# A change to a kernel

A Trainium2 kernel in raw Bass for eight cores. Each change is traced through the code before it is run; then its result is given, and at the end why.

## The inputs

From the reference program:

~~~python
D_MODEL = 1024
BATCH = 1
SEQ = 512
DEPTH = 2
D_MIX = D_MODEL
GLA_HEADS = 4
GLA_DK = 64
GLA_DV = 128
GLA_WIDTH = GLA_HEADS * GLA_DV
GLA_KEY_WIDTH = GLA_HEADS * GLA_DK
GLA_GATE_RANK = 16
GLA_GATE_TEMP = 16.0
GLA_CHUNK = 64
MLA_HEADS = 4
MLA_NOPE = 128
MLA_ROPE = 64
MLA_QK = MLA_NOPE + MLA_ROPE
MLA_DV = 128
MLA_WIDTH = MLA_HEADS * MLA_DV
MLA_Q_RANK = 256
MLA_KV_RANK = 128
ROPE_THETA = 10000.0
Q_BLOCK = 128
EPS = 1e-6
IN_SPLITS = (GLA_KEY_WIDTH, GLA_KEY_WIDTH, GLA_WIDTH, GLA_GATE_RANK, GLA_WIDTH,
             MLA_Q_RANK, MLA_KV_RANK, MLA_ROPE, MLA_WIDTH)
D_IN = sum(IN_SPLITS)
DEPTH_2 = 1
HEAD_DIM = 64
DIL_GROUPS = ((128, 1), (512, 4), (2048, 16))
N_GROUPS = 3
HEADS_PER_GROUP = 4
N_ATTN_HEADS = N_GROUPS * HEADS_PER_GROUP
ATTN_W = N_ATTN_HEADS * HEAD_DIM
ATTN_OUT_W = HEADS_PER_GROUP * HEAD_DIM
BLK = 128
SGU_CHUNK = 128
SGU_GROUPS = 4
SGU_W = 512
SGU_GROUP_W = SGU_W // SGU_GROUPS
N_BRANCH = 2
MEM_LEN = 256
MEM_HEADS = 4
def setup_inputs(seed=0):
    out = dict(first_inputs(seed))
    for name, value in second_inputs(seed + 1).items():
        if name != "x":
            out[name + "_2"] = value
    return out
def setup_inputs(seed=0):
    import zlib
    import numpy as np
    out = dict(_drawn_inputs(seed))
    spreads = {}
    factors = {'b_gla_gate': 8.0,
     'gla_norm_g': 4.099,
     'mla_q_norm_g': 8.0,
     'mla_kv_norm_g': 8.0,
     'q_head_g': 8.0,
     'k_head_g': 8.0,
     'g_mix_2': 6.139,
     'b_gate_2': 3.853,
     'g_sgu_2': 8.0,
     'g_cross_2': 8.0,
     'g_mem_2': 8.0,
     'g_ffn_2': 11.857}
    for name, (base, spread) in spreads.items():
        noise = np.random.default_rng([zlib.crc32(name.encode()), seed]).standard_normal(out[name].shape)
        drawn = base * np.exp(spread * noise) if base else spread * noise
        out[name] = __import__('jax').numpy.asarray(drawn.astype(out[name].dtype))
    for name, factor in factors.items():
        out[name] = (out[name] * factor).astype(out[name].dtype)
    return out
~~~

## The kernel

This version passes the check below. Parts that the changes do not touch are left out, as marked.

~~~python
from contextlib import ExitStack
import numpy as np
import concourse.bass as bass
from concourse import mybir
ALU = mybir.AluOpType
ACT = mybir.ActivationFunctionType
F32 = mybir.dt.float32
F32R = mybir.dt.float32r
I32 = mybir.dt.int32
U32 = mybir.dt.uint32
AX_X = mybir.AxisListType.X
N_CORES = 8
P = 128
S = 512
D = 1024
T = S // P
DK = D // P
KB = 1024
EPS = 1e-6
NEG = -3.0e38
PAD_SCORE = -1.0e30
DEPTH = 2
GH, GDK, GDV, GCH = 4, 64, 128, 64
NCH = S // GCH
MH, NOPE, ROPE, MDV = 4, 128, 64, 128
QK = NOPE + ROPE
QR_RANK, KV_RANK = 256, 128
COL_QK, COL_V, COL_LR, COL_GG, COL_C, COL_MG = 0, 512, 1024, 1040, 1552, 2000
C_W = QR_RANK + KV_RANK + ROPE
RANK = 16
# ... lines 31 to 33 left out
OWN_ROWS = slice(P - OWN, P)
# ... lines 35 to 46 left out
FFN = FF // FFW
STAGES = 4
HRING = 6
# ... lines 50 to 52 left out
LAST_SLOTS = 8
TEMP_SLOTS = 3
FFN_SLOTS = 4
# ... lines 56 to 59 left out
UNIT = 1024
# ... lines 61 to 64 left out
LOOK_DVE_OWN = 4
# ... lines 66 to 91 left out
    units, blocks = [], {}
    def stream(key, pieces, row0, k_tiles, n, per=2):
        ids = []
        for k0 in range(0, k_tiles, per):
# ... lines 96 to 98 left out
        blocks[key] = ids
# ... lines 100 to 152 left out
        self.known, self.value = known, {}
        self.marks, self.readers, self.bank, self.units = {}, {}, {}, {}
    def add(self, sem, key, by=1):
        self.value[sem] = self.value.get(sem, 0) + by
        self.marks[key] = (sem, self.value[sem])
# ... lines 158 to 160 left out
        self.counts, self.sems, self.engine = counts, sems, engine
        self.seen, self.last = {}, (None, 0)
    def wait_ge(self, sem, value):
        if value > self.seen.get(id(sem), 0):
            self.engine.wait_ge(sem, value)
            self.seen[id(sem)] = value
    def mark(self, sem, *key, frees=None, by=1):
        name, value = self.counts.add(sem, (sem,) + key, by)
        self.last = (self.sems[name], value)
        if frees is not None:
            self.counts.readers.setdefault(frees, []).append(self.counts.marks[(sem,) + key])
        return by
    def raises(self, key, frees=None):
        return self.sems[key[0]], self.mark(*key, frees=frees)
def program(nc, ctx, known, a, out):
    c = Counts(known)
    sems = {name: ctx.enter_context(nc.semaphore(name)) for name in SEMAPHORES}
    def done(*key):
        if known is None:
            return None, 0
        name, value = known.marks[key]
        return sems[name], value
    def at(*key):
        return done(*key)[1]
    def sb(name, shape, dt=F32):
        return ctx.enter_context(nc.sbuf_tensor(name, shape, dt))
    ident = sb("ident", [P, P])
# ... lines 188 to 191 left out
    w_hi = sb("w_hi", [P, HRING, UNIT], F32R)
    w_lo = sb("w_lo", [P, HRING, UNIT], F32R)
# ... lines 194 to 202 left out
    st = sb("st", [P, 640])
# ... lines 204 to 210 left out
    def place(name, shape, at, dt=F32):
# ... lines 212 to 220 left out
    a_hi, a_lo = a_hl[:, 0], a_hl[:, 1]
    xn = place("xn", [P, T, D], 0)
# ... lines 223 to 302 left out
    psum = ctx.enter_context(nc.psum_tensor("psum", [P, 8, 512], F32))
    SS, RS, RV, RT = 0, 32, 64, 128
    DEN, NMX, RD = 160, 200, 240
    MX2, LSE, AL, SUM2, SLOPE, HEAD_SHIFT = 280, 300, 320, 340, 350, 360
    MEM_SS, MEM_RS, SV_SS, SV_RS, OWN_SS, OWN_RS, OWN_REST = 370, 374, 378, 380, 382, 384, 386
    KPS, QS, RQ = 448, 464, 480
    HALF, TRG = 500, 512
    GLA_SS, GLA_RS = 400, 416
    def tile_columns(t):
        half_, odd = divmod(t, 2)
        return slice(half_ * 2 * P + odd, (half_ + 1) * 2 * P, 2)
    def x_tile(ap, t):
# ... lines 315 to 323 stand in the diff
        return ap.rearrange("p (i c) -> p i c", c=8)[:, :, 2:8]
    def by_six(ap):
        return ap[:, 0:KEPT].rearrange("p (i j) -> p i j", j=6)
    def needed_pieces(dst, src):
        to, six = dst.rearrange("p (t i q) -> p t i q", t=T, q=2), by_six(src).rearrange("p i j -> p j i")
        return [(to[:, 2:T, :, 0], six[:, 0:2, :]), (to[:, :, :, 1], six[:, 2:6, :])]
# ... lines 330 to 335 left out
    def unseen(l, i):
        first = mask_at[T] if (l, i) == (1, 1) else mask_at[i]
# ... lines 338 to 340 left out
    units, blocks = weight_units()
# ... lines 342 to 354 left out
    def unit_view(ring, u, kk, n):
        return ring[:, ring_row(u), 0:kk * n].rearrange("p (k n) -> p k n", k=kk)
# ... lines 357 to 367 left out
    IN_FFN = OLD + OLD_SLOTS
    FIRST = IN_FFN + FFN_SLOTS
    EARLY = FIRST + 1
    slot_sem.append(IN_FFN)
# ... lines 372 to 376 left out
    slots += [w_rings[:, s + half_, :] for part_ in (rows[0:HRING - OWN_RING], rows[HRING - OWN_RING:]) for half_ in (0, HRING)
              for s in part_]
    slot_sem += list(range(FIRST, FIRST + RING_SLOTS))
    first_own = blocks[("k2p",)][0][0]
    def last_of(*key):
        return blocks[key][-1][0]
    scored = ("psum_ready", "s", 1, MH - 1, T - 1)
# ... lines 384 to 390 stand in the diff
            (first_own - 4, MORE + 1, ("psum_ready", "go", 1, 1, 1), n_units),
            (first_own + 2, LATE + 1, ("psum_ready", "krT", 1, 1), last_of("v2p")),
            (first_own + 3, TEMP, ("psum_ready", "knT", 1, MH - 1), last_of("u")),
            (first_own + 4, MORE + 3, ("q_roped", 1), n_units),
            (first_own + 6, LATE + 3, scored, last_of("q2", 1)),
            (first_own + 7, LATE + 0, scored, n_units),
            (first_own + 8, MORE + 0, scored, n_units),
            (first_own + 9, LATE + 2, scored, last_of("v2p")),
            (first_own + 10, LATE + 4, scored, last_of("v2p")),
            (first_own + 11, TEMP + 1, scored, last_of("g", 1)),
            (first_own + 12, TEMP + 2, scored, last_of("g", 3)),
# ... lines 402 to 405 left out
    half_ = LAST_SLOTS // 2
# ... lines 407 to 428 left out
    def raw_view(u):
        kk, n, _ = units[u]
        return slots[slot_of[u]][:, 0:kk * n]
    by_vector = {u for l in range(DEPTH) for key in (("mg", l), ("wog", l, 0), ("wog", l, 1))
# ... lines 433 to 439 left out
    for i, (_, name, n) in enumerate(GAINS):
# ... lines 441 to 444 left out
    def gain(name, k):
        return gains[:, row[name] + k:row[name] + k + 1]
    def gains_of(name, n, k=0):
        return gains[:, row[name] + k:row[name] + k + n].unsqueeze(2).to_broadcast([P, n, OWN])
    def own_tiles(ps, n=4):
        return ps[:, 0:n * OWN].rearrange("p (k i) -> p k i", k=n)
    norms = [("norm", 0), ("norm", 1), "mix"]
# ... lines 452 to 456 left out
    def _(engine):
        pe = Engine(c, sems, engine)
        holder, count, done_units, ring = [None] * 8, [0], [0], list(range(8))
        def take(key):
            b = ring[count[0] % len(ring)]
            count[0] += 1
            if holder[b] is not None:
                for reader in (known.readers[holder[b]] if known else []):
                    pe.wait_ge(sems[reader[0]], reader[1])
            holder[b] = key
            c.bank[key] = b
            return psum[:, b, :]
        def skip(n):
            count[0] += n
        def ready(key):
            c.units[key] = done_units[0]
            return pe.mark("psum_ready", *key)
        def transposes(key, pieces, dst_n=P):
# ... lines 475 to 478 left out
            ins.then_inc(sems["psum_ready"], ready(key))
        def product(key, mode, outs, n, hi, lo, x_key=None, sel=token_tile, cols=slice(0, S), k0=0,
                    banks=None, final=True, needed=()):
            first = banks is None
            banks = banks or {}
            total = sum(kk for _, kk in blocks[key])
            k = 0
            for u, kk in blocks[key]:
                pe.wait_ge(*done("w_split", u))
                wh, wl = (unit_view(r, u, kk, n) for r in (w_hi, w_lo))
                for j in range(kk):
                    if x_key is not None:
                        pe.wait_ge(*done(*x_key, k0 + k))
                    for m in outs:
                        if m not in banks:
                            banks[m] = take(key + (m,))
                        if mode == "tok":
                            xh, xl = sel(hi[:, k0 + k, :], m), sel(lo[:, k0 + k, :], m)
                            pairs = [(xh, wh[:, j, :]), (xh, wl[:, j, :]), (xl, wh[:, j, :])]
                            ps = banks[m][:, 0:n]
                        else:
                            f = slice(m * P, min((m + 1) * P, n))
                            if m in needed:
                                xh, xl = needed_columns(hi[:, k0 + k, :]), needed_columns(lo[:, k0 + k, :])
                            else:
                                xh, xl = hi[:, k0 + k, cols], lo[:, k0 + k, cols]
                            pairs = [(wh[:, j, f], xh), (wh[:, j, f], xl), (wl[:, j, f], xh)]
                            ps = banks[m][0:f.stop - f.start, 0:cols.stop - cols.start]
                            if m in needed:
                                ps = by_six(banks[m][0:f.stop - f.start, :])
                        for i, (lhs, rhs) in enumerate(pairs):
                            ins = nc.tensor.matmul(ps, lhs, rhs, start=(first and k == 0 and i == 0),
                                                   stop=(final and k == total - 1 and i == 2))
                        last = k == total - 1
                        if last and m == outs[-1]:
                            done_units[0] += 1
                        if last:
                            ins.then_inc(sems["psum_ready"], ready(key + (m,)))
                    k += 1
                if k < total:
                    done_units[0] += 1
                    ins.then_inc(sems["w_used"], pe.mark("w_used"))
                c.marks[("w_used", u)] = c.marks[("w_used",) if k < total else ("psum_ready",) + key + (outs[-1],)]
            return banks
        def product_by_token(keys, tiles, hi, lo, x_key=None, k0=0):
            for t in tiles:
                for key in keys:
                    ps = take(key + (t,))
                    total = sum(kk for _, kk in blocks[key])
                    k = 0
                    for u, kk in blocks[key]:
                        pe.wait_ge(*done("w_split", u))
                        wh, wl = (unit_view(r, u, kk, 512) for r in (w_hi, w_lo))
                        for j in range(kk):
                            if x_key is not None:
                                pe.wait_ge(*done(*x_key, k0 + k))
                            xh, xl = (x_tile(s_[:, k0 + k, :], t) for s_ in (hi, lo))
                            nc.tensor.matmul(ps, xh, wh[:, j, :], start=(k == 0), stop=False)
                            nc.tensor.matmul(ps, xh, wl[:, j, :], start=False, stop=False)
                            ins = nc.tensor.matmul(ps, xl, wh[:, j, :], start=False, stop=(k == total - 1))
                            k += 1
                        if t == T - 1:
                            done_units[0] += 1
                            if k < total:
                                ins.then_inc(sems["w_used"], pe.mark("w_used"))
                                c.marks[("w_used", u)] = c.marks[("w_used",)]
                    ins.then_inc(sems["psum_ready"], ready(key + (t,)))
                    if t == T - 1:
                        c.marks[("w_used", u)] = c.marks[("psum_ready",) + key + (t,)]
        def norm_transposes(nm, tiles):
# ... lines 549 to 575 stand in the diff
            product(("qk", l), "feat", range(4), 512, a_hi, a_lo, needed=needed[0:2])
            pe.wait_ge(sems["lr_copied"], at("lr_copied", l))
            pe.wait_ge(sems["load_small"], at("load_small"))
            for m in range(2):
                ps = take(("logit", l, m))
                ins = nc.tensor.matmul(ps, gate_up[:, l, m * P:(m + 1) * P], lr_t[:, :], start=True, stop=True)
                ins.then_inc(sems["psum_ready"], ready(("logit", l, m)))
# ... lines 583 to 585 left out
            product(("gg", l), "feat", range(4), 512, a_hi, a_lo, needed=needed)
# ... lines 587 to 591 left out
            def gla_scores(tp):
                both = [take(("gs", l, tp, par)) for par in range(2)]
                for tt in range(2):
                    tok = slice((2 * tp + tt) * P, (2 * tp + tt + 1) * P)
                    for m in range(2):
                        for par in range(2):
# ... lines 598 to 600 left out
                            if (tt, m) == (1, 1):
                                ins.then_inc(sems["psum_ready"], ready(("gs", l, tp, par)))
# ... lines 603 to 615 left out
                    ins.then_inc(sems["psum_ready"], ready(("gu", l, tp, cc)))
# ... lines 617 to 639 left out
                                    ins.then_inc(sems["psum_ready"], ready(("go", l, tp, par)))
# ... lines 641 to 651 left out
            for b in range(2):
                product(("uq", l, b), "tok", range(t0, T), 2 * QK, ct_hi, ct_lo, x_key=("c_split", l),
                        sel=token_tile if l == 0 else query_tile)
# ... lines 655 to 675 left out
            def mla_scores(h):
                pe.wait_ge(sems["qkT"], at("qkT", l, "qr", h // 2))
                r = HALVES[h % 2]
                for tiles in (range(t0, 2), range(2, T)) if h == 0 else (range(t0, T),):
# ... lines 680 to 682 left out
                    for i, ps, n, tok in sums:
                        ins = nc.tensor.matmul(ps[:, 0:n], q_rt[r, h // 2, tok], k_rt[r, h // 2, 0:n],
                                               start=False, stop=True)
                        ins.then_inc(sems["psum_ready"], ready(("s", l, h, i)))
            def mla_turn(h):
                for i in range(t0, T):
                    pe.wait_ge(*done("probs", l, h, i))
# ... lines 690 to 692 left out
            def mla_out(h):
# ... lines 694 to 698 left out
                for j in range(T):
                    pe.wait_ge(*done("probs_t", l, h, j))
                    seen = slice((max(j, t0) - t0) * P, (T - t0) * P)
                    ins = nc.tensor.matmul(ps[:, seen], v_m[:, j, h, :], probs_t[:, j, seen],
                                           start=(j == 0), stop=(j == T - 1))
                ins.then_inc(sems["psum_ready"], ready(("pv", l, h)))
            mla_scores(0)
            for h in range(MH):
                if h + 1 < MH:
# ... lines 708 to 714 stand in the diff
            total = sum(kk for _, kk in blocks[key])
            k = 0
            for u, kk in blocks[key]:
                pe.wait_ge(*done("w_raw", u))
                raw = raw_view(u).rearrange("p (k n) -> p k n", k=kk)
                for j in range(kk):
                    pe.wait_ge(*done(*wait(k)))
                    ins = nc.tensor.matmul(ps[HALVES[j % 2], 0:n], lhs(k), raw[:, j, :], start=(first and k < 2),
                                           stop=(final and k >= total - 2), skip_group_check=True)
                    k += 1
                done_units[0] += 1
                if k < total:
                    ins.then_inc(sems["w_used"], pe.mark("w_used"))
                    c.marks[("w_used", u)] = c.marks[("w_used",)]
            ins.then_inc(sems["psum_ready"], ready(key))
            c.marks[("w_used", u)] = c.marks[("psum_ready",) + key]
        def turn(key, parts, by=fold):
            ps = take(("T",) + key)
            m = 0
            for part_, n in parts:
                pe.wait_ge(*done("staged", *part_))
# ... lines 736 to 739 left out
            ins.then_inc(sems["psum_ready"], ready(("T",) + key))
# ... lines 741 to 747 left out
            ins.then_inc(sems["psum_ready"], ready(("hT", nm, b)))
# ... lines 749 to 768 left out
            ins.then_inc(sems["psum_ready"], ready(("ds", g)))
# ... lines 770 to 775 left out
        ps = take(("wsT",))
        for g in range(4):
            ins = nc.tensor.transpose(ps[:, g * OWN:(g + 1) * OWN], ws[:, g, :], ident[0:OWN, 0:OWN])
        ins.then_inc(sems["psum_ready"], ready(("wsT",)))
# ... lines 780 to 790 left out
                ins.then_inc(sems["psum_ready"], ready(("mix",)))
# ... lines 792 to 801 left out
        ps = take(("dv",))
# ... lines 803 to 817 left out
        ins.then_inc(sems["psum_ready"], ready(("dv",)))
# ... lines 819 to 839 left out
        ps = take(("cs",))
# ... lines 841 to 844 left out
        ins.then_inc(sems["psum_ready"], ready(("cs",)))
# ... lines 846 to 852 left out
        ps = take(("cpv",))
# ... lines 854 to 859 left out
        ins.then_inc(sems["psum_ready"], ready(("cpv",)))
# ... lines 861 to 872 left out
        def ffn_down(i, halves=range(2)):
            for b in halves:
                own_product(("dn", i, b), lambda k: f_prod[:, i % 3, k, :], lambda k: ("f_prod", i), ps=sums[b],
                               first=(i == 0), final=(i == FFN - 1))
# ... lines 877 to 889 left out
    def _(engine):
        act = Engine(c, sems, engine)
        rounded, look_ahead = [0], [LOOK]
        def round_until(n):
            while rounded[0] < min(n, n_units):
                u = rounded[0]
                rounded[0] += 1
                if u in direct:
                    continue
                kk, n_, _ = units[u]
                act.wait_ge(*done("w_raw", u))
                if ring_before(u) is not None:
                    act.wait_ge(*done("w_used", ring_before(u)))
                nc.scalar.activation(w_hi[:, ring_row(u), 0:kk * n_], raw_view(u),
                    ACT.Copy).then_inc(sems["w_hi"], act.mark("w_hi", u))
        def bank_of(*key, look=None):
            if known is not None:
                round_until(known.units[key] + (look or look_ahead[0]))
            act.wait_ge(sems["psum_ready"], at("psum_ready", *key))
# ... lines 909 to 942 stand in the diff
                nc.scalar.activation(a_hi[:, k, 0:n_tok], ps[:, 0:n_tok], ACT.Copy, scale=gain(gname, k)).then_inc(sems["x_hi"],
                    act.mark("x_hi", nm, k))
        for l in range(DEPTH):
# ... lines 946 to 955 stand in the diff
                    act.wait_ge(sems["y_split"], at("y_split", 0, 7))
                nc.scalar.activation(cbuf[:, t, :], ps[:, 0:C_W + RANK], ACT.Copy).then_inc(sems["c_copied"],
                    act.mark("c_copied", l, t, frees=("c", l, t)))
            for t in range(T):
                ps = bank_of("v", l, t)
                nc.scalar.activation(v_g[:, t, :], ps, ACT.Copy).then_inc(sems["v_copied"], act.mark("v_copied", l,
# ... lines 962 to 967 left out
            nc.scalar.activation(lr_t[:, :], ps[0:RANK, :], ACT.Copy).then_inc(sems["lr_copied"],
                act.mark("lr_copied", l, frees=("lrT", l)))
            for m in range(4):
                ps = bank_of("qk", l, m)
                if l == 0 or m >= 2:
                    nc.scalar.activation(whole(qk_t[:, m, :], l), whole(ps, l, True), ACT.Copy).then_inc(sems["qk_copied"],
                        act.mark("qk_copied", l, m, frees=("qk", l, m)))
                else:
                    for dst, src in needed_pieces(qk_t[:, m, :], ps):
                        nc.scalar.activation(dst, src, ACT.Copy).then_inc(sems["qk_copied"], act.mark("qk_copied", l,
# ... lines 978 to 1002 left out
                    act.wait_ge(sems["psum_ready"], at("psum_ready", "s", l - 1, MH - 1, T - 1))
# ... lines 1004 to 1036 left out
            for b in range(2):
                for t in range(t0, T):
                    ps = bank_of("uq", l, b, t)
                    for hh in range(2):
# ... lines 1041 to 1043 left out
                        nc.scalar.activation(sq_act[:, 2 * ((b * (T - t0) + t) % 2) + hh, :], ps[:, hh * QK:(hh + 1) * QK], ACT.Square,
                            accum_out=st[:, col:col + 1]).then_inc(sems["act_sq"], act.mark("act_sq"))
# ... lines 1046 to 1143 left out
        ps = bank_of("T", "q2")
# ... lines 1145 to 1170 left out
        ps = bank_of("sv", 0)
        nc.scalar.activation(sv[:, :], ps, ACT.Gelu_apprx_tanh).then_inc(sems["sv_gelu"],
            act.mark("sv_gelu", frees=("sv", 0)))
        ps = bank_of("T", "u")
        nc.scalar.activation(u_t[:, :, :], own_tiles(ps), ACT.Gelu_apprx_tanh).then_inc(sems["u_gelu"],
            act.mark("u_gelu", frees=("T", "u")))
        ps = bank_of("wsT")
# ... lines 1178 to 1197 left out
        ps = bank_of("dv")
# ... lines 1199 to 1207 left out
        ps = bank_of("T", "qc")
        nc.scalar.activation(qc_t[:, :, :], own_tiles(ps), ACT.Copy).then_inc(sems["qc_copied"],
            act.mark("qc_copied", frees=("T", "qc")))
        ps = bank_of("cs")
# ... lines 1212 to 1221 left out
        ps = bank_of("cpT")
        nc.scalar.activation(pct[:, :, :].rearrange("p m i -> p (m i)"), ps, ACT.Copy).then_inc(sems["pct"],
            act.mark("pct", frees=("cpT",)))
        ps = bank_of("cpv")
# ... lines 1226 to 1230 left out
            act.wait_ge(sems["psum_ready"], at("psum_ready", "T", *before))
# ... lines 1232 to 1235 left out
        for i in range(FFN):
            look = 2 if i >= FFN - 2 else HRING - 1
# ... lines 1238 to 1246 left out
        for b in range(2):
            half_ = slice(b * D // 2, (b + 1) * D // 2)
            act.wait_ge(sems["own_x"], at("own_x", "fin", b))
            nc.scalar.activation(own_sq[OWN_ROWS, half_], x[OWN_ROWS, T - 1, half_], ACT.Square,
                accum_out=st[OWN_ROWS, OWN_SS + b:OWN_SS + b + 1]).then_inc(sems["own_squares"],
                act.mark("own_squares", "fin", b))
        act.wait_ge(sems["own_rs"], at("own_rs", "fin"))
        nc.scalar.activation(xn[OWN_ROWS, T - 1, 0:D // 2], xn[OWN_ROWS, T - 1, 0:D // 2], ACT.Copy,
            scale=st[OWN_ROWS, OWN_RS:OWN_RS + 1]).then_inc(sems["result_act"], act.mark("result_act"))
    @block.vector
    def _(engine):
# ... lines 1258 to 1261 left out
        def split_low(u):
            kk, n_, _ = units[u]
            dve.wait_ge(sems["w_hi"], at("w_hi", u))
# ... lines 1265 to 1274 left out
        def lo_past(key, look=None):
            if known is not None:
                lo_until(known.units[key] + (look or look_ahead[0]))
        def bank_of(*key, look=None):
            lo_past(key, look)
            dve.wait_ge(sems["psum_ready"], at("psum_ready", *key))
            return bank(key)
        def rsqrt(n, scale, sig, first=0, ss=SS, to=RS, rest=-0.5 * EPS, part_=slice(0, P)):
# ... lines 1283 to 1309 left out
        def split_lo(sig, lo, src, hi, frees=None, scalar=None):
            if scalar is None:
                v.tensor_tensor(lo, src, hi.bitcast(F32), ALU.subtract).then_inc(*dve.raises(sig, frees=frees))
            else:
                v.scalar_tensor_tensor(out=lo, in0=src, scalar=scalar, in1=hi.bitcast(F32), op0=ALU.mult,
                    op1=ALU.subtract).then_inc(*dve.raises(sig, frees=frees))
        def norm_tile(nm, t):
            rest = -0.5 * EPS
            if t == T - 1 and nm != norms[0]:
                rest = st[:, HALF + 1:HALF + 2]
                dve.wait_ge(sems["half_squares"], at("half_squares", nm))
                v.tensor_scalar(rest, st[:, HALF:HALF + 1], -0.5 / D, -0.5 * EPS, ALU.mult,
                    ALU.add).then_inc(sems["dve_step"], dve.mark("dve_step"))
            dve.wait_ge(sems["x_squares"], at("x_squares", nm, t))
            rsqrt(1, 1.0 / D, ("x_rs", nm, t), first=t, rest=rest)
            if t == T - 1:
                dve.wait_ge(*dve.last)
                v.tensor_scalar(xn[:, t, 0:D // 2], x[:, t, 0:D // 2], st[:, RS + t:RS + t + 1], None,
# ... lines 1328 to 1340 stand in the diff
        def residual(key, b, tiles):
            for t in tiles:
                ps = bank_of(*key, b, t, look=2)
                v.tensor_tensor(x[:, t, b * 512:(b + 1) * 512], x[:, t, b * 512:(b + 1) * 512], ps,
                    ALU.add).then_inc(sems["dve_step"], dve.mark("dve_step", frees=key + (b, t)))
        def residual_tile(key, halves, nm, t, first=0):
            if t == first:
                dve.wait_ge(*dve.last)
            for b in halves:
                ps = bank_of(*key, b, t, look=2)
                name = ("x", nm, t) if b == 1 else ("x_half", nm) if t == T - 1 else STEP
                v.tensor_tensor(x[:, t, b * 512:(b + 1) * 512], x[:, t, b * 512:(b + 1) * 512], ps,
                    ALU.add).then_inc(*dve.raises(name, frees=key + (b, t)))
# ... lines 1354 to 1426 left out
                    dve.mark("angles"))
        dve.wait_ge(*dve.last)
        v.memset(intra[:, :, :], 0.0).then_inc(sems["dve_step"], dve.mark("dve_step"))
        for l in range(DEPTH):
            nm = ("norm", l)
# ... lines 1432 to 1449 stand in the diff
            else:
                dve.wait_ge(*dve.last)
                v.memset(qk_t[:, 0:2, 0:2 * P:2], 0.0).then_inc(sems["dve_step"], dve.mark("dve_step"))
            for t in range(T):
# ... lines 1454 to 1460 stand in the diff
            dve.wait_ge(*dve.last)
            v.tensor_reduce(st[:, SS:SS + 4], csq[:, :, 0:256], AX_X, ALU.add).then_inc(sems["dve_step"],
                dve.mark("dve_step"))
            dve.wait_ge(*dve.last)
            v.tensor_reduce(st[:, SS + 4:SS + 8], csq[:, :, 256:384], AX_X, ALU.add).then_inc(sems["dve_step"],
                dve.mark("dve_step"))
            dve.wait_ge(*dve.last)
            v.tensor_reduce(st[:, KPS:KPS + 4], csq[:, :, 384:C_W], AX_X, ALU.add).then_inc(sems["dve_step"],
# ... lines 1469 to 1474 left out
            v.tensor_tensor(cbuf[:, :, 0:256], cbuf[:, :, 0:256], st[:,
                RS:RS + 4].unsqueeze(2).to_broadcast([P, T, 256]), ALU.mult).then_inc(sems["dve_step"],
                dve.mark("dve_step"))
            dve.wait_ge(*dve.last)
            v.tensor_tensor(cbuf[:, :, 256:384], cbuf[:, :, 256:384], st[:,
                RS + 4:RS + 8].unsqueeze(2).to_broadcast([P, T, 128]), ALU.mult).then_inc(sems["c_norm"],
# ... lines 1481 to 1556 left out
                        dve.wait_ge(sems["psum_ready"], at("psum_ready", "go", l, tp - 1, par))
# ... lines 1558 to 1731 left out
        def put_on_stage(key, n=512, look=None):
# ... lines 1733 to 1736 left out
                dve.wait_ge(sems["psum_ready"], at("psum_ready", *last_turn))
# ... lines 1738 to 1740 left out
            residual_tile(("wom", DEPTH - 1), (0, 1), "mix", t, first=1)
# ... lines 1742 to 1818 left out
        ps = bank_of("mix")
# ... lines 1820 to 1830 left out
        ps = bank_of("dp", 2)
# ... lines 1832 to 1863 left out
        ps = bank_of("cs")
# ... lines 1865 to 1884 left out
                dve.wait_ge(sems["psum_ready"], at("psum_ready", "dn", i - 3, 1))
# ... lines 1886 to 1890 left out
        for b in range(2):
            own_residual(("dn", FFN - 1), b, "fin")
            half_ = slice(b * D // 2, (b + 1) * D // 2)
# ... lines 1894 to 1903 left out
    def _(engine):
# ... lines 1905 to 1916 left out
        def lo_until(n):
            while split[0] < min(n, n_units):
# ... lines 1919 to 1922 left out
                kk, n_, _ = units[u]
                pool.wait_ge(sems["w_hi"], at("w_hi", u))
# ... lines 1925 to 1927 left out
                    0:kk * n_].bitcast(F32), ALU.subtract).then_inc(sems["w_split"], pool.mark("w_split", u))
# ... lines 1929 to 1954 left out
        for group, cols, first in ((0, slice(0, P), -P), (0, slice(P, 2 * P), -P - 1),
# ... lines 1956 to 1959 left out
            g.iota(part_.bitcast(I32), [[2, cols.stop - cols.start]], base=first, channel_multiplier=-2).then_inc(
# ... lines 1961 to 1968 left out
    def _(engine):
        sp = Engine(c, sems, engine)
        load = nc.sync.dma_start
        def put(sem, dst, src, key=None, **kw):
            load(dst, src, **kw).then_inc(sems[sem], sp.mark(sem, by=16))
            c.marks[key or (sem,)] = c.marks[(sem,)]
        loaded = [0]
        def load_units(n):
            while loaded[0] < min(n, n_units):
                u = loaded[0]
                kk, n_, _ = units[u]
                if freed_by[u] is not None:
                    sp.wait_ge(*done(*freed_by[u]))
                put(slot_semaphore(slot_sem[slot_of[u]]), raw_view(u), a["weights"][u, :, 0:kk * n_], key=("w_raw", u))
                loaded[0] += 1
        def spread(ap, n):
            return ap.partition_broadcast(n)
        xa = a["x"].rearrange("(t p) d -> p t d", p=P)
        for t in range(T):
# ... lines 1988 to 1993 stand in the diff
        put("load_small", gate_up[:, :, :], a["w_gla_gate_up"].rearrange("l r n -> r l n"))
        for l in range(DEPTH):
            put("load_small", headg[:, l, 0, :], spread(a["q_head_g"][l, NOPE:QK], P))
            put("load_small", headg[:, l, 1, :], spread(a["k_head_g"][l, NOPE:QK], P))
        for i in range(T):
# ... lines 1999 to 2001 left out
        load_units(2 * RRING + EARLY_SLOTS)
        sp.wait_ge(*done("w_split", RRING + EARLY_SLOTS - 1))
# ... lines 2004 to 2007 left out
            sp.wait_ge(sems["psum_ready"], at("psum_ready", *key))
# ... lines 2009 to 2014 left out
        for b, ready in enumerate(("result_act", "result")):
            half_ = slice(b * D // 2, (b + 1) * D // 2)
            sp.wait_ge(sems[ready], at(ready))
# ... lines 2018 to 2021 left out
def packed_weights(inputs):
    units, _ = weight_units()
    out = np.zeros((len(units), P, UNIT), np.float32)
    for u, (kk, n, pieces) in enumerate(units):
        at = 0
# ... lines 2027 to 2032 left out
def core_inputs(core, x_all, positions, w_sgu, b_sgu):
    run, odd = divmod(core, 2)
# ... lines 2035 to 2038 left out
    first, second = window[:2 * P], window[2 * P:]
    tiles = np.concatenate([first[0::2], first[1::2], second[0::2], second[1::2]])
# ... lines 2041 to 2052 left out
def kernel(**inputs):
# ... lines 2054 to 2061 left out
    for core in range(N_CORES):
# ... lines 2063 to 2067 left out
    for _ in range(2):
# ... lines 2069 to 2077 left out
    for core in range(N_CORES):
        run, odd = divmod(core, 2)
        result[0, run * P + odd:(run + 1) * P:2] = r.results[core]["out_0"]
    return result
~~~

## The check

Each version is built for the chip and then run in the instruction-level simulator with its race detector on. The run must end, and the outputs must be finite and agree with the reference within bounds. A version can fail by a data race, a semaphore race, a deadlock, NaN or inf, wrong values, a read of memory that it has not written, or a refusal by the build. The simulator fills memory that was never written with NaN and refuses most reads of bytes that still belong to an earlier tile.

## Change 1, to the kernel above

~~~diff
--- before.py
+++ after.py
@@ -315,9 +315,16 @@
         return ap[:, tile_columns(t)]
     def token_tile(ap, t):
         return ap[:, t * P:(t + 1) * P]
-    def mixed_columns(t):
-        first_ = (0, 4, 2, 6)[t]
-        return lambda ap: ap.rearrange("p (i c) -> p c i", c=8)[:, first_:first_ + 2, :]
+    def half_columns(ap, l, half_):
+        if l == 0:
+            return ap[:, half_ * 2 * P:(half_ + 1) * 2 * P]
+        return ap.rearrange("p (g c) -> p g c", c=4)[:, :, 2 * half_:2 * half_ + 2]
+    def half_of_bank(ps, k, l):
+        ps = ps[:, (k % 2) * 2 * P:(k % 2 + 1) * 2 * P]
+        return ps if l == 0 else ps.rearrange("p (g j) -> p g j", j=2)
+    def tile_in_half(ps, t, l):
+        odd = t % 2
+        return ps[:, odd:2 * P:2] if l == 0 else ps.rearrange("p (i a j) -> p a j i", a=2, j=2)[:, odd]
     def mixed_tile(ap, t):
         return ap[:, t:S:T]
     def needed_columns(ap):
@@ -384,7 +391,7 @@
     joins = {0: [(s, None, n_units) for s in range(RRING)]
              + [(EARLY + s, None, RRING + EARLY_SLOTS - 1) for s in range(EARLY_SLOTS)]}
     for u_, *joining in (
-            (first_own - 22, FIRST, ("psum_ready", "hT", ("norm", 1), DK - 1), last_of("wo2", 1)),
+            (first_own - 22, FIRST, ("psum_ready", "hT", ("norm", 1), 1, DK // 2 - 1), last_of("wo2", 1)),
             (first_own - 3, OLD, ("gla_intra", 1, 1, 1), n_units),
             (first_own + 15, IN_FFN + 2, ("psum_ready", "pv", 1, MH - 1), n_units),
             (first_own + 16, OLD + 1, ("exps", 1, MH - 1, T - 1), n_units),
@@ -549,27 +556,68 @@
             banks = []
             for t, cols in tiles:
                 for k in range(DK):
-                    by_vector = nm == norms[0] and t < T - 2
+                    if t == T - 1 and k == 0:
+                        pe.wait_ge(sems["xn"], at("xn", nm, t))
+                    if k == (0 if t < T - 1 else DK // 2):
+                        pe.wait_ge(sems["xn_act"], at("xn_act", nm, t))
+                    if len(banks) < DK:
+                        banks.append(take(("hT", nm, k)))
+                    ins = nc.tensor.transpose(banks[k][:, cols], xn[:, t, k * P:(k + 1) * P], ident[:, :])
+                    if t == T - 1:
+                        ins.then_inc(sems["psum_ready"], ready(("hT", nm, k)))
+        def half_transposes(l, half_):
+            nm, banks = ("norm", l), []
+            for t in (2 * half_, 2 * half_ + 1):
+                for k in range(DK):
+                    by_vector = l == 0 and t < T - 1
                     if (t == T - 1 or by_vector) and k == 0:
                         pe.wait_ge(sems["xn"], at("xn", nm, t))
                     if k == (0 if t < T - 1 else DK // 2) and not by_vector:
                         pe.wait_ge(sems["xn_act"], at("xn_act", nm, t))
-                    if len(banks) < DK:
-                        banks.append(take(("hT", nm, k)))
-                    ins = nc.tensor.transpose(cols(banks[k]) if callable(cols) else banks[k][:, cols], xn[:, t, k * P:(k + 1) * P],
-                                              ident[:, :])
-                    if t == T - 1:
-                        ins.then_inc(sems["psum_ready"], ready(("hT", nm, k)))
+                    if len(banks) <= k // 2:
+                        banks.append(take(("hT", nm, half_, k // 2)))
+                    to = banks[k // 2][:, (k % 2) * 2 * P:(k % 2 + 1) * 2 * P]
+                    ins = nc.tensor.transpose(tile_in_half(to, t, l), xn[:, t, k * P:(k + 1) * P], ident[:, :])
+                    if t % 2 == 1 and k % 2 == 1:
+                        ins.then_inc(sems["psum_ready"], ready(("hT", nm, half_, k // 2)))
+        def product_by_halves(key, l, n, hi, lo, sel, turned_behind):
+            for half_ in range(2):
+                banks, k = {}, 0
+                for i, (u, kk) in enumerate(blocks[key]):
+                    pe.wait_ge(*done("w_split", u))
+                    wh, wl = (unit_view(r, u, kk, n) for r in (w_hi, w_lo))
+                    for j in range(kk):
+                        pe.wait_ge(*done("x_split", ("norm", l), half_, k))
+                        for m in (2 * half_, 2 * half_ + 1):
+                            if k == 0:
+                                banks[m] = take(key + (m,))
+                            ps = banks[m][:, 0:n]
+                            xh, xl = sel(hi[:, k, :], m), sel(lo[:, k, :], m)
+                            nc.tensor.matmul(ps, xh, wh[:, j, :], start=(k == 0), stop=False)
+                            nc.tensor.matmul(ps, xh, wl[:, j, :], start=False, stop=False)
+                            ins = nc.tensor.matmul(ps, xl, wh[:, j, :], start=False, stop=(k == DK - 1))
+                            if k == DK - 1:
+                                if m == T - 1:
+                                    done_units[0] += 1
+                                ins.then_inc(sems["psum_ready"], ready(key + (m,)))
+                        k += 1
+                    if half_ == 1:
+                        if k < DK:
+                            done_units[0] += 1
+                            ins.then_inc(sems["w_used"], pe.mark("w_used"))
+                        c.marks[("w_used", u)] = c.marks[("w_used",) if k < DK else ("psum_ready",) + key + (T - 1,)]
+                    if half_ == 0 and i == turned_behind:
+                        half_transposes(l, 1)
         pe.wait_ge(sems["const"], at("const", "ident"))
         pe.wait_ge(sems["load_gains"], at("load_gains"))
         transposes(("gains",), [(g_rows[0:NROW, :], 0)])
         for l in range(DEPTH):
             nm = ("norm", l)
             t0 = FIRST_TILE[l]
-            norm_transposes(nm, [(t, tile_columns(t) if l == 0 else mixed_columns(t)) for t in range(T)])
+            if l == 0:
+                half_transposes(l, 0)
             sel, needed = (token_tile, ()) if l == 0 else (mixed_tile, range(4))
-            xk = ("x_split", nm)
-            product(("c", l), "tok", range(T), C_W + RANK, a_hi, a_lo, x_key=xk, sel=sel)
+            product_by_halves(("c", l), l, C_W + RANK, a_hi, a_lo, sel, 2 if l == 0 else 1)
             product(("v", l), "tok", range(T), 512, a_hi, a_lo, sel=sel)
             pe.wait_ge(sems["c_copied"], at("c_copied", l, T - 1))
             transposes(("lrT", l), [(cbuf[:, t, C_W:C_W + RANK], t * P) for t in range(T)])
@@ -708,7 +756,12 @@
                     mla_scores(h + 1)
                 mla_turn(h)
                 mla_out(h)
-            product_by_token([("wom", l, 0), ("wom", l, 1)], range(t0, T), a_hi, a_lo, x_key=("y_split", l), k0=GH)
+            out_of = [("wom", l, 0), ("wom", l, 1)]
+            product_by_token(out_of, range(t0, T - 1), a_hi, a_lo, x_key=("y_split", l), k0=GH)
+            product_by_token(out_of[0:1], [T - 1], a_hi, a_lo, k0=GH)
+            if l + 1 < DEPTH:
+                half_transposes(l + 1, 0)
+            product_by_token(out_of[1:2], [T - 1], a_hi, a_lo, k0=GH)
         def own_product(key, lhs, wait, n=512, ps=None, first=True, final=True):
             if ps is None:
                 ps = take(key)
@@ -909,34 +962,37 @@
             return bank(key)
         xn_shared = (("norm", 1), "mix")
         before = {("norm", 1): ("wom", 0, 1, 3), "mix": ("wom", 1, 1, 3)}
-        def norm_squares(nm, tiles=range(T)):
-            if known is not None and nm in before:
+        def scale_tile(nm, t):
+            first = 0 if t < T - 1 else D // 2
+            act.wait_ge(sems["x_rs"], at("x_rs", nm, t))
+            nc.scalar.activation(xn[:, t, first:D], x[:, t, first:D], ACT.Copy,
+                scale=st[:, RS + t:RS + t + 1]).then_inc(sems["xn_act"], act.mark("xn_act", nm, t))
+        def square_half(nm, t):
+            act.wait_ge(*done("x_half", nm))
+            nc.scalar.activation(xn[:, t, 0:D // 2], x[:, t, 0:D // 2], ACT.Square,
+                accum_out=st[:, HALF:HALF + 1]).then_inc(sems["half_squares"], act.mark("half_squares", nm))
+        def square_tile(nm, t, begin=0):
+            act.wait_ge(*done("x", nm, t))
+            nc.scalar.activation(xn[:, t, begin:D], x[:, t, begin:D], ACT.Square,
+                accum_out=st[:, SS + t:SS + t + 1]).then_inc(sems["x_squares"], act.mark("x_squares", nm, t))
+        def norm_squares(nm, tiles):
+            if known is not None:
                 round_until(known.units[before[nm]] + HRING - 4)
-            in_halves = nm != norms[0]
-            def scale(t):
-                first = 0 if t < T - 1 else D // 2
-                act.wait_ge(sems["x_rs"], at("x_rs", nm, t))
-                nc.scalar.activation(xn[:, t, first:D], x[:, t, first:D], ACT.Copy,
-                    scale=st[:, RS + t:RS + t + 1]).then_inc(sems["xn_act"], act.mark("xn_act", nm, t))
             for t in tiles:
-                if t == T - 1 and in_halves:
-                    act.wait_ge(*done("x_half", nm))
-                    nc.scalar.activation(xn[:, t, 0:D // 2], x[:, t, 0:D // 2], ACT.Square,
-                        accum_out=st[:, HALF:HALF + 1]).then_inc(sems["half_squares"], act.mark("half_squares", nm))
-                act.wait_ge(*done("x", nm, t))
-                if t == tiles[0] and nm in xn_shared:
+                if t == T - 1:
+                    square_half(nm, t)
+                if t == tiles[0]:
                     act.wait_ge(*done("xn_free", nm))
-                begin = 0
-                if t == T - 1 and in_halves:
-                    begin = D // 2
-                nc.scalar.activation(xn[:, t, begin:D], x[:, t, begin:D], ACT.Square,
-                    accum_out=st[:, SS + t:SS + t + 1]).then_inc(sems["x_squares"], act.mark("x_squares", nm, t))
-                if in_halves:
-                    scale(t)
-            if nm == norms[0]:
-                scale(T - 2)
-                scale(T - 1)
-                round_until(1)
+                square_tile(nm, t, D // 2 if t == T - 1 else 0)
+                scale_tile(nm, t)
+        def round_half(l, half_, ks, look=0):
+            nm = ("norm", l)
+            for k in ks:
+                ps = bank_of("hT", nm, half_, k // 2, look=look)
+                if l > 0 and half_ == 0 and k >= GH:
+                    act.wait_ge(sems["psum_ready"], at("psum_ready", "wom", l - 1, 1, T - 1))
+                nc.scalar.activation(half_columns(a_hi[:, k, :], l, half_), half_of_bank(ps, k, l), ACT.Copy,
+                    scale=gain(nm, k)).then_inc(sems["x_hi"], act.mark("x_hi", nm, half_, k))
         def norm_round(nm, gname, n_tok=S):
             for k in range(DK):
                 ps = bank_of("hT", nm, k, look=HRING - 4 + (k >= 4) + (k >= 6))
@@ -946,10 +1002,30 @@
             nm = ("norm", l)
             t0 = FIRST_TILE[l]
             n_q = (T - t0) * P
-            norm_squares(nm)
+            first_units = [u for u, _ in blocks[("c", l)]]
             if l == 0:
+                square_tile(nm, 0)
+                square_tile(nm, 1)
+                round_until(first_units[0] + 1)
+                square_tile(nm, 2)
+                round_until(first_units[1] + 1)
                 act.wait_ge(sems["gains"], at("gains"))
-            norm_round(nm, nm)
+                round_half(l, 0, range(6))
+                round_until(first_units[2] + 1)
+                round_half(l, 0, range(6, DK))
+                square_tile(nm, 3)
+                round_until(first_units[3] + 1)
+                scale_tile(nm, T - 1)
+            else:
+                norm_squares(nm, range(T - 1))
+                round_half(l, 0, range(GH))
+                square_half(nm, T - 1)
+                square_tile(nm, T - 1, D // 2)
+                round_until(first_units[2] + 1)
+                round_half(l, 0, range(GH, DK))
+                scale_tile(nm, T - 1)
+                round_until(first_units[3] + 1)
+            round_half(l, 1, range(DK))
             for t in range(T):
                 ps = bank_of("c", l, t)
                 if t == 0 and l > 0:
@@ -1328,13 +1404,21 @@
                     ALU.mult).then_inc(sems["xn"], dve.mark("xn", nm, t))
         def first_tile(nm, t):
             norm_tile(nm, t)
-            if t < T - 2:
+            if t < T - 1:
                 dve.wait_ge(*dve.last)
                 v.tensor_scalar(xn[:, t, :], x[:, t, :], st[:, RS + t:RS + t + 1], None,
                     ALU.mult).then_inc(sems["xn"], dve.mark("xn", nm, t))
+        def split_half(l, half_, ks, look=None):
+            nm = ("norm", l)
+            for k in ks:
+                ps = bank_of("hT", nm, half_, k // 2, look=0)
+                dve.wait_ge(sems["x_hi"], at("x_hi", nm, half_, k | 1))
+                split_lo(("x_split", nm, half_, k), half_columns(a_lo[:, k, :], l, half_), half_of_bank(ps, k, l),
+                         half_columns(a_hi[:, k, :], l, half_), frees=("hT", nm, half_, k // 2) if k % 2 == 1 else None,
+                         scalar=gain(nm, k))
         def norm_split(nm, gname, n_tok=S):
             for k in range(DK):
-                ps = bank_of("hT", nm, k, look=(1 if nm == norms[0] else 2) + k // 2)
+                ps = bank_of("hT", nm, k, look=2 + k // 2)
                 dve.wait_ge(sems["x_hi"], at("x_hi", nm, k))
                 split_lo(("x_split", nm, k), a_lo[:, k, 0:n_tok], ps[:, 0:n_tok], a_hi[:, k, 0:n_tok],
                          frees=("hT", nm, k), scalar=gain(gname, k))
@@ -1432,18 +1516,26 @@
             t0 = FIRST_TILE[l]
             n_q = (T - t0) * P
             if l == 0:
-                for t in range(T):
+                for t in range(2):
                     first_tile(nm, t)
                     if t == 0:
                         ps = bank_of("gains", look=-1)
                         dve.wait_ge(*dve.last)
                         v.tensor_copy(gains[:, :], ps[:, 0:NROW]).then_inc(sems["gains"],
                             dve.mark("gains", frees=("gains",)))
+                split_half(l, 0, range(DK))
+                for t in range(2, T):
+                    first_tile(nm, t)
             else:
-                for t in range(T):
+                for t in range(T - 1):
                     residual_tile(("wom", l - 1), (0, 1), nm, t)
                     norm_tile(nm, t)
-            norm_split(nm, nm)
+                residual_tile(("wom", l - 1), (0,), nm, T - 1)
+                split_half(l, 0, range(GH))
+                residual_tile(("wom", l - 1), (1,), nm, T - 1)
+                norm_tile(nm, T - 1)
+                split_half(l, 0, range(GH, DK))
+            split_half(l, 1, range(DK))
             if l == 0:
                 lo_until(6)
                 angles()
@@ -1454,7 +1546,7 @@
                 lo_past(("c", l, t))
                 dve.wait_ge(sems["c_copied"], at("c_copied", l, t))
             csq = xn[:, 0:2, :].rearrange("p a b -> p (a b)")[:, 0:T * C_W].rearrange("p (t w) -> p t w", t=T)
-            dve.wait_ge(sems["psum_ready"], at("psum_ready", "hT", nm, DK - 1))
+            dve.wait_ge(sems["psum_ready"], at("psum_ready", "hT", nm, 1, DK // 2 - 1))
             dve.wait_ge(*dve.last)
             v.tensor_tensor(csq, cbuf[:, :, 0:C_W], cbuf[:, :, 0:C_W], ALU.mult).then_inc(sems["dve_step"],
                 dve.mark("dve_step"))
@@ -1988,6 +2080,8 @@
             put(f"load_x{t}", x[:, t, :], xa[:, t, :], key=("x", norms[0], t))
             if t == 0:
                 put("load_gains", g_rows[0:NROW, :], a["gains"])
+            else:
+                load_units(t)
         load_units(RRING + 1)
         put("load_place_sg_b", st[:, TRG + AT:TRG + 2 * AT].bitcast(I32), a["positions"], key=("place_read",))
         load_units(RRING + EARLY_SLOTS)
~~~

### Trace

1. Hunks in order.
 - Helpers: `mixed_columns` goes; `half_columns`, `half_of_bank` and `tile_in_half` come.
 - `joins`: the FIRST slot waits for `("hT", ("norm",1), 1, 3)`.
 - PE: `half_transposes` packs two k of one token half into a bank; `product_by_halves` does c for tiles 0,1, then 2,3.
 - PE wom: tile 3 is split around `half_transposes(l + 1, 0)`.
 - ACT: squares, scales and rounds are split by half; `x_hi` and `hT` keys gain a half index.
 - DVE: `split_half`, a new order of norm and residual, and a new csq wait.
 - SP: `load_units(t)` between the x tiles.

2. Do the columns agree? Layer 1: the old map sent tile t to columns 8i + (0,4,2,6)[t] + j. `tile_in_half` puts it at 4i + 2a + j of a 256-column half with a = t%2. With q = 2g + j and g = 2i + a, `half_columns` stores it at 4g + 2·half + j = 8i + 4a + 2·half + j. This gives 0, 4, 2, 6 for t = 0..3, the same map. `mixed_tile` m reads columns m mod 4, so m = 0,1 need only half 0. Layer 0: `ps[:, odd:2*P:2]` equals `tile_columns`, and `token_tile` 0,1 lie in columns 0..255. Outputs of 2×64 and inputs of 128 columns match, and these transposes are fp32, 4 bytes wide.

3. Can two engines meet in a packed bank? PE raises a pair only at `t % 2 == 1 and k % 2 == 1`, after both k. ACT reads both parts. DVE waits `x_hi` at `k | 1`, so ACT has left the bank before DVE enters. The free mark is DVE's odd k. PE's next use waits for that mark.

4. Bank ring, layer 0. Gains takes one bank, half 0 four, c0 and c1 two, half 1 the eighth and then gains' bank and the banks of pairs 0 and 1. c2 and c3 take those of pairs 2 and 3. Half 1 comes behind unit 2, so PE has already waited for k = 0..5; the pair 0 and 1 banks need k = 1 and 3. c3 needs k = 7, which half 0 itself consumes. No cycle here.

5. Ring, layer 1. Takes run wom0 t3, hT0..3, wom1 t3, c0, c1, then half 1. The eighth take before wom1 t3 is wom1 t1, freed by a residual not dependent on it. c0 and c1 reuse the t2 wom banks. Half 1 uses the wom0 t3 bank, then pairs 0, 1, 2. Pair 2 needs `x_split` k = 5, which DVE gives after `residual_tile(..., (1,), nm, T - 1)` and `norm_tile`. Their input wom1 t3 precedes c on PE. Thus it proceeds.

6. ACT against DVE, layer 1. ACT: squares and scales t = 0..2, round k 0..3, `square_half`, `square_tile` 3, round k 4..7, scale 3, half 1. DVE: tiles 0..2, residual b=0 (`x_half`), split k 0..3, residual b=1 (`x`), norm 3, split k 4..7. DVE's k 0..3 splits need ACT's first rounds, and those precede ACT's `x_half` wait. DVE's norm 3 needs the squares, which precede rounds 4..7. Every wait points backwards.

7. Is a_hi overwritten under wom? Rows k ≥ 4 feed wom (`k0=GH`). ACT waits for `("wom", l - 1, 1, T - 1)` at k ≥ GH, and DVE has waited for the same product in the residual. Rows 0..3 are not read by wom; the `hT` count comes after earlier matmuls, and the Trainium skill's tensor engine page has matmuls complete in program order. Half 1 writes fall in columns 2,3 mod 4, while PE reads columns 0,1 mod 4: disjoint bytes.

8. `product_by_token(..., [T - 1])` drops `x_key`. The first call covers tiles up to 2 and waits for `y_split` of each k, and y_split is keyed by k, not tile. Covered on the same queue.

9. xn at layer 0. DVE scales t = 0,1,2 wholly and the first half of 3; ACT scales the second half of 3. PE: `by_vector = l == 0 and t < T - 1` selects `xn` for 0..2, and t = 3 waits `xn` at k=0 and `xn_act` at k=4. Layer 1 has `xn_act` for 0..2. DVE's scale follows `x_squares`, so the square's scratch write is over. Gains: DVE reads them after `x_hi`, and ACT waited for `gains` before rounding.

10. `look=0` reaches `(look or look_ahead[0])`, so 0 means the default, not zero. Does that close a cycle? Let N be the first c unit of layer 1. wom should be four units (four k, two a unit, two keys), so `hT` half 0 carries N−2. ACT then rounds to N−2+LOOK and needs `w_used` of unit N−9+LOOK. With LOOK ≤ 6 that is at most N−3, finished by wom0 t3 before the transposes. Half 1 carries N and needs at most N−1, also finished. At layer 0, LOOK ≤ 6 rounds need only loads. The value of LOOK is left out.

11. DVE's default must not exceed what ACT rounds: both use the same keys, so it holds if DVE's look is no larger. At layer 0 the half 1 transposes stand behind `w_split` of unit 2. If DVE splits that unit, its look must be at least 3. The owners of the c units and DVE's value are left out, so this does not become a finding. At layer 1, c0 and c1 are covered by `look=2` on wom1 t3 (N+2).

12. `w_used` and counts. Only half 1 marks a c unit used, after its last matmul. The last unit takes `psum_ready` of c3. Half 0 marks no unit used, so nothing is released early; it does not raise `done_units` either.

13. FIRST's join: its load waits for half 1, which waits for c units 0 and 1. Are they loaded before unit first_own−22? Layer 1 holds about 30 units before the own ones, c first, so that unit lies beyond c. The exact list is left out, but the margin is several units.

14. csq overwrites xn tiles 0,1 after `("hT", nm, 1, 3)`, the last transpose of the norm. rsqrt scratch for tile 3: `x_squares` 3 follows ACT's `scale_tile` 2, which waited `x_rs` 2. SP's early loads use slots free from the start, in unit order. The "mix" calls of `norm_squares` and `norm_transposes` are left out; with mix's residuals starting at tile 1, an explicit tile list fits.

15. No printed line yields a fault. The riskiest access is layer 1's early write of a_hi rows while wom still runs, closed by the `("wom", l - 1, 1, T - 1)` wait at k ≥ GH. The remaining risk is a deadlock through the hidden look-ahead values. The forecast is a pass.

Verdict before the run: it passes the check (chance of passing: 77 in 100).

### Result

The version passed the check. It also gave the right result on a Trainium2 chip.

## Why change 1 passed

A near version failed with a data race:

~~~text
PsumBankConflict: PSUM bank conflict (core 0): DVE READ(psum) and the earlier Activation READ(psum) both use PSUM bank 1, partitions 0-31, and nothing orders them: the earlier instruction is Activation instruction #9 and engine DVE is only synchronized with Activation instructions through #8.
Prior Instruction I-3621 : ACT Activation out=[dt.float32r@a_hl_set+512:[[8192, 128], [1, 256]]] in=[dt.float32@psum_set+768:[[4096, 128], [1, 256]], 0, dt.float32@gains_set+5:[[84, 128], [1, 1]], 0] func=ActivationFunctionType.Copy  update:S[x_hi]++1
[cut]
~~~

From that version to this one:

~~~diff
--- before.py
+++ after.py
@@ -1011,7 +1011,7 @@
                 round_until(first_units[1] + 1)
                 act.wait_ge(sems["gains"], at("gains"))
-                round_half(l, 0, range(5))
+                round_half(l, 0, range(6))
                 round_until(first_units[2] + 1)
-                round_half(l, 0, range(5, DK))
+                round_half(l, 0, range(6, DK))
                 square_tile(nm, 3)
                 round_until(first_units[3] + 1)
@@ -1413,5 +1413,5 @@
             for k in ks:
                 ps = bank_of("hT", nm, half_, k // 2, look=0)
-                dve.wait_ge(sems["x_hi"], at("x_hi", nm, half_, k))
+                dve.wait_ge(sems["x_hi"], at("x_hi", nm, half_, k | 1))
                 split_lo(("x_split", nm, half_, k), half_columns(a_lo[:, k, :], l, half_), half_of_bank(ps, k, l),
                          half_columns(a_hi[:, k, :], l, half_), frees=("hT", nm, half_, k // 2) if k % 2 == 1 else None,
~~~

The easiest place to break is the bank that holds two k. `half_transposes` puts k even in columns 0..255 and k odd in 256..511 of one bank. It raises one count for the pair, at `if t % 2 == 1 and k % 2 == 1`. ACT then reads both parts and DVE reads both. Different columns do not separate them: the Trainium skill's PSUM page has two engines collide per bank and quadrant, reads against reads included.

The near version waited for `at("x_hi", nm, half_, k)`. Its message names ACT's read at `psum_set+768`, which is bank 1, column 256, with output `a_hl_set+512`: layer 0, half 0, k = 1. DVE, synchronized only through ACT #8, was likely in its split of k = 0 in that bank. Here `k | 1` makes DVE wait for the odd k, ACT's last read of the pair. DVE marks the bank free only on odd k, and `take` waits for that before PE writes again.

In the code, `range(6)` puts both reads of pair 2 before the explicit `round_until(first_units[2] + 1)`. With `range(5)` and `k | 1`, DVE's k = 4 would stand behind that call, likely only a delay (not run). Since `look=0` means the hidden default, a LOOK of 3 or more already rounds unit 2 before k = 0, and then the call does nothing.

The early layer 1 rounding is also ordered: a_hi rows 4 to 7 wait for `"wom", l - 1, 1, T - 1`.

The trace in hindsight. The forecast was right. Step 3 decided it: the free mark on odd k, and `x_hi` at `k | 1`, the very point the near version lacked. Step 15 ranked the a_hi write as riskier, but both risks were closed.

Step 11 is false in "c0 and c1 are covered by `look=2`": products c0 and c1 read units N to N+3, and N+2 as the bound reaches only N and N+1. If DVE splits them, that is enough to reach the half 1 transposes, after which `split_half(l, 1, ...)` can split more.

Step 14 does not hold for layer 0 where it says that `x_squares` 3 follows ACT's `scale_tile` 2. At layer 0 ACT calls `scale_tile` only for tile 3, and DVE scales tile 2 itself in `first_tile`, before its norm of tile 3.

Steps 10 and 11 rested on hidden look-ahead values and unit owners, step 13 on a guess of "about 30 units". The passing run shows that none of these deadlocked; it does not give their values.

To carry over. When a change packs two work items into one PSUM bank that two engines read, check that the second engine waits for the first engine's last read of the whole bank, not only of its own item.
